# A change to a kernel

A Trainium2 kernel in Tile for eight cores. Each change is traced through the code before it is run; then its result is given, and at the end why.

## The inputs

From the reference program:

~~~python
D_MODEL = 1024
BATCH = 1
SEQ = 512
DEPTH = 1
D_SC = 512
SC_KERNEL = 3
D_POOL = 512
POOL_WINDOWS = (2, 4, 8, 16)
N_POOL_GROUPS = 4
POOL_GROUP = D_POOL // N_POOL_GROUPS
POOL_OUT_GROUP = D_MODEL // N_POOL_GROUPS
D_CONF = 512
CONF_KERNEL = 31
N_DIFF_HEADS = 4
DIFF_HEAD_DIM = 64
D_DIFF_QK = N_DIFF_HEADS * 2 * DIFF_HEAD_DIM
D_DIFF_V = N_DIFF_HEADS * 2 * DIFF_HEAD_DIM
Q_BLOCK = 128
N_BRANCHES = 4
N_IN = 3 * D_SC + D_POOL + 2 * D_CONF + 2 * D_DIFF_QK + D_DIFF_V + N_BRANCHES * D_MODEL
D_FF = 2816
FFN_KERNEL = 3
EPS = 1e-6
kernel_name = "hybrid_parallel_gated_mixers"
_first_inputs = setup_float32
_narrow_inputs = setup_float32
~~~

The reference program's inputs, by name, type and shape, before any split over the cores:

~~~text
x: bfloat16 [1, 512, 1024]
mix_norm: bfloat16 [1, 1024]
w_in: bfloat16 [1, 1024, 8704]
sc_conv: bfloat16 [1, 3, 512]
sc_out: bfloat16 [1, 512, 1024]
pool_w: bfloat16 [1, 4, 128, 256]
pool_scale: bfloat16 [1, 1024]
conf_conv: bfloat16 [1, 31, 512]
conf_conv_b: bfloat16 [1, 512]
conf_ln_g: bfloat16 [1, 512]
conf_ln_b: bfloat16 [1, 512]
conf_out: bfloat16 [1, 512, 1024]
q_norm: bfloat16 [1, 64]
k_norm: bfloat16 [1, 64]
lambda_q1: bfloat16 [1, 64]
lambda_k1: bfloat16 [1, 64]
lambda_q2: bfloat16 [1, 64]
lambda_k2: bfloat16 [1, 64]
diff_subln: bfloat16 [1, 128]
diff_out: bfloat16 [1, 512, 1024]
w_o: bfloat16 [1, 1024, 1024]
ffn_norm: bfloat16 [1, 1024]
ffn_up: bfloat16 [1, 1024, 5632]
ffn_conv: bfloat16 [1, 3, 5632]
ffn_down: bfloat16 [1, 2816, 1024]
~~~

## The kernel

This version passes the check below.

~~~python
import numpy as np
from concourse import bass, mybir
from concourse.libnrt import ArmIdentity
from concourse.kernels.custom_comms.operand import get_peer_info
BF = mybir.dt.bfloat16
FP16 = mybir.dt.float16
F32 = mybir.dt.float32
ALL = ("core_a", "core_b", "hbm")
Q4 = ("core_a", "core_b")
GROUP = [list(range(8))]
ACT = mybir.ActivationFunctionType
OP = mybir.AluOpType
EPS = 1e-6
NEG = -1e30
HALO = 32
OWN = 256
LOC = HALO + OWN
S = 512
def input_shard_spec():
    return {
        "sc_conv": (None, None, Q4),
        "sc_out": (None, None, Q4),
        "pool_w": (None, Q4, None, None),
        "pool_scale": (None, Q4),
        "conf_conv": (None, None, Q4),
        "conf_conv_b": (None, Q4),
        "conf_ln_g": (None, Q4),
        "conf_ln_b": (None, Q4),
        "conf_out": (None, None, Q4),
        "diff_out": (None, None, Q4),
        "ffn_down": (None, ALL, None),
    }
def _cores():
    return {a.logical: a.pa for a in (ArmIdentity(k, n=128) for k in range(128))}
def _bf16(a):
    import ml_dtypes
    return np.ascontiguousarray(a.astype(ml_dtypes.bfloat16))
def _masks():
    out = np.zeros((2, 128, 896), np.float32)
    row = np.arange(128)[:, None]
    for h in range(2):
        for c0, n, r0 in ((0, 384, 0), (384, 512, 128)):
            out[h, :, c0:c0 + 256] = 0.0 if h else -NEG
            out[h, :, c0 + 256:c0 + n] = np.where(np.arange(n - 256)[None] <= row + r0, 0.0, -NEG)
    return out
def _halo():
    out = np.ones((2, 96, 1), np.float32)
    out[0, 0:HALO] = 0.0
    return out
def _bands():
    out = np.zeros((8, 128, 512), np.float32)
    s = np.arange(128)[:, None]
    t = np.arange(128)[None, :]
    for g, w in enumerate((2, 4, 8, 16)):
        inside = (s <= t) & (s > t - w)
        edge = inside / np.minimum(t + 1, w) - (s == t)
        inner = inside / w - (s == t)
        before = (s - 128 > t - w) / w
        for h in range(2):
            o = out[2 * g + h]
            o[:, 0:128] = inner if h else edge
            o[:, 128:256] = inner
            o[:, 256:384] = before
            if h:
                o[0:HALO, 384:512] = before[128 - HALO:]
    return out
def kernel(tc, ins, outs):
    nc = tc.nc
    pid = nc.partition_id()
    q4 = nc.snap(pid // 2)
    half = nc.snap(pid % 2)
    E = mybir.EngineType
    with tc.sbuf_pool(name="sb", bufs=1) as pool, tc.psum_pool(name="ps", bufs=7) as psum:
        with tc.manual_schedule(engines={E.PE, E.DVE, E.Activation, E.Pool, E.SP}):
            _body(tc, nc, pool, psum, ins, outs, pid, q4, half)
def _body(tc, nc, pool, psum, ins, outs, pid, q4, half):
    def sb(shape, name, dt=BF, tag=None):
        return pool.tile(shape, dt, name=name, tag=tag or name)
    def ps():
        return psum.tile([128, 512], F32, name="ps", tag="ps")
    def psb(dt=BF):
        return psum.tile([128, 1024], dt, name="psb", tag="ps")
    mm, tr = nc.tensor.matmul, nc.tensor.transpose
    V, A, P = nc.vector, nc.scalar, nc.gpsimd
    AX = mybir.AxisListType.X
    I32 = mybir.dt.int32
    ident_d = nc.inline_tensor(_bf16(np.eye(128)), name="ident_c")
    masks_d = nc.inline_tensor(_bf16(_masks()), name="masks_c")
    bands_d = nc.inline_tensor(_bf16(_bands()), name="bands_c")
    halo_d = nc.inline_tensor(_halo(), name="halo_c")
    xw = sb([96, 3, 1024], "xw")
    ident = sb([128, 128], "ident")
    hm = sb([96, 1], "hm", F32)
    ones_bf = sb([128, 128], "ones_bf")
    V.memset(ones_bf[:], 1.0)
    ones_row = ones_bf[:].unsqueeze(1).broadcast_to([128, 4, 128])
    junk = sb([128, 1024], "junk")
    xin = ins["x"][0]
    nc.sync.dma_start(out=xw[:, 1, :], in_=xin[bass.ds(half * 256 + 64, 96), :])
    nc.gpsimd.dma_start(out=ident[:], in_=ident_d[:, :])
    nc.scalar.dma_start(out=xw[HALO:96, 0, :], in_=xin[bass.ds(half * 256, 64), :])
    A.activation(junk[:, 0:1], ones_bf[:, 0:1], ACT.Sqrt)
    nc.sync.dma_start(out=xw[0:HALO, 0, :], in_=xin[bass.ds(half * 224, HALO), :])
    nc.scalar.dma_start(out=xw[:, 2, :], in_=xin[bass.ds(half * 256 + 160, 96), :])
    nc.scalar.dma_start(out=hm[:], in_=halo_d[bass.ds(half, 1), :, :].rearrange("o p n -> (o p) n"))
    parB = sb([32, 128], "parB")
    V.memset(parB[:], 0.0)
    eps = sb([128, 1], "eps", F32)
    V.memset(eps[:], EPS)
    nhalf = sb([128, 2], "nhalf", F32)
    V.memset(nhalf[:], -0.5)
    qTz = sb([128, 2, 256], "qTz", FP16)
    V.memset(qTz[:], 0.0)
    parA = sb([8, 128], "parA")
    parC = sb([31, 128], "parC")
    parD = sb([10, 128], "parD")
    parK = sb([2, 128], "parK")
    fcv = sb([6, 352], "fcv")
    nc.gpsimd.dma_start(out=parC[:, :], in_=ins["conf_conv"][0])
    nc.gpsimd.dma_start(out=parA[:, :], in_=ins["mix_norm"][0].rearrange("(k p) -> k p", p=128))
    R = {n: i for i, n in enumerate(("conf_conv_b", "conf_ln_g", "conf_ln_b", "diff_subln",
                                     "lambda_q1", "lambda_k1", "lambda_q2", "lambda_k2", "sc_conv"))}
    def prow(eng, n, cols=128, c0=0, rows=1):
        src = ins[n][0] if rows > 1 else ins[n][:, :]
        return eng.dma_start(out=parB[R[n]:R[n] + rows, c0:c0 + cols], in_=src)
    for n in ("conf_conv_b", "lambda_q1", "lambda_k1", "lambda_q2", "lambda_k2"):
        prow(nc.gpsimd, n, 64 if n[0] == "l" else 128)
    chain = []
    def load(out, in_, depth=3):
        d = nc.sync.dma_start(out=out, in_=in_)
        if len(chain) >= depth:
            tc.add_manual_dep(d.ins, chain[-depth].ins.name, mybir.DependencyInfo(mybir.DependencyClass.Sync, mybir.DependencyReason.DATA), reason="pace")
        chain.append(d)
    wz_src = ins["w_in"][0][:, 0:4608].rearrange("(k p) (i q n) -> p k i q n", p=128, i=9, q=4)
    wz = sb([128, 8, 9, 128], "wz")
    slot = {"q": 0, "k": 1, "a": 2, "g": 3, "v": 4, "pool": 5, "b": 6, "c": 7, "x": 8}
    col = {"b": 0, "c": 1, "x": 2, "pool": 3, "a": 4, "g": 5, "q": 6, "k": 7, "v": 8}
    def load_z(n):
        load(out=wz[:, :, slot[n], :], in_=wz_src[:, :, col[n], bass.ds(q4, 1), :], depth=2 if n in "cxb" else 4)
    def wzt(n, k):
        return wz[:, k, slot[n], :]
    masks = sb([128, 896], "masks")
    bands = sb([128, 512], "bands")
    for n in ("q", "k", "g"):
        load_z(n)
    for d in range(2):
        nc.sync.dma_start(out=parK[0:1, 64 * d:64 * d + 64], in_=ins["q_norm"][:, :])
        nc.sync.dma_start(out=parK[1:2, 64 * d:64 * d + 64], in_=ins["k_norm"][:, :])
    for n in ("a", "v", "pool", "c"):
        load_z(n)
    nc.sync.dma_start(out=masks[:], in_=masks_d[bass.ds(half, 1), :, :].rearrange("o p n -> (o p) n"))
    load_z("x")
    load_z("b")
    wg = sb([128, 8, 4, 256], "wg")
    wg_src = ins["w_in"][0][:, 4608:8704].rearrange("(k p) (b q n) -> p k b q n", p=128, b=4, q=4)
    def load_g(b):
        for k in (0, 4):
            load(out=wg[:, k:k + 4, b, :], in_=wg_src[:, k:k + 4, b, bass.ds(q4, 1), :])
    load_g(1)
    nc.sync.dma_start(out=bands[:], in_=bands_d[bass.ds(pid, 1), :, :].rearrange("o p n -> (o p) n"))
    pw = sb([128, 256], "pw")
    nc.sync.dma_start(out=pw[:], in_=ins["pool_w"][0, 0])
    nc.sync.dma_start(out=parD[0:2, :], in_=ins["pool_scale"][0].rearrange("(a p) -> a p", p=128))
    nc.sync.dma_start(out=parD[2:10, :], in_=ins["ffn_norm"][0].rearrange("(k p) -> k p", p=128))
    fc_src = ins["ffn_conv"][0].rearrange("t (g n) -> t g n", g=2)
    wout = {}
    xo = sb([64, 1024], "xo")
    for t, (n, b) in enumerate((("sc_out", 0), ("conf_out", 2), ("diff_out", 3))):
        load_g(b)
        wout[n] = sb([128, 4, 256], n)
        load(out=wout[n][:], in_=ins[n][0].rearrange("(q p) n -> p q n", p=128))
        nc.sync.dma_start(out=fcv[2 * t:2 * t + 2, :], in_=fc_src[t, :, bass.ds(pid * 352, 352)])
    for h in range(2):
        nc.sync.dma_start(out=xo[h * 32:(h + 1) * 32, :], in_=ins["x"][0, bass.ds(pid * 32 + h * 256, 32), :])
    wo = sb([128, 8, 1024], "wo")
    wo_src = ins["w_o"][0].rearrange("(k p) n -> p k n", p=128)
    def load_wo(parts):
        for n, k in parts:
            load(out=wo[:, k:k + 4, n:n + 256], in_=wo_src[:, k:k + 4, n:n + 256], depth=3)
    wo_parts = [(n, k) for n in range(0, 1024, 256) for k in (0, 4)]
    load_wo(wo_parts[:6])
    wup = sb([128, 8, 2, 352], "wup")
    wup_src = ins["ffn_up"][0].rearrange("(k p) (g n) -> p k g n", p=128, g=2)
    FT = [(0, 128), (128, 128), (256, 96)]
    wdn = sb([128, 3, 1024], "wdn")
    def held(d, after):
        tc.add_manual_dep(d.ins, after.ins.name, mybir.DependencyInfo(mybir.DependencyClass.Sync, mybir.DependencyReason.DATA), reason="late")
    def load_wup(parts, after):
        for j, (g, k) in enumerate(parts):
            load(out=wup[:, k:k + 4, g, :], in_=wup_src[:, k:k + 4, g, bass.ds(pid * 352, 352)])
            if j == 0:
                held(chain[-1], after)
    def load_wdn(after):
        for i, (o, n) in enumerate(FT):
            load(out=wdn[0:n, i, :], in_=ins["ffn_down"][0, o:o + n, :])
            if i == 0:
                held(chain[-1], after)
    stall = sb([128, 8, 4], "stall", F32)
    gat = sb([128, 4, OWN], "gat")
    gsc = sb([128, 4, OWN], "gsc")
    gcf = sb([128, 4, OWN], "gcf")
    mrow = [sb([128, 8, 32], f"mrow{a}") for a in range(2)]
    kT = sb([128, 512], "kT", FP16)
    vpeer = sb([128, 2, 128], "vpeer")
    import contextlib
    es = contextlib.ExitStack()
    cc = es.enter_context(tc.collective(replica_groups=GROUP, shared_outs=[t[:] for t in (stall, gsc, gat, gcf, *mrow, kT, vpeer)], sems=9))
    cores = _cores()
    def to_peer(out, in_, sem):
        for arm in tc.SwitchCoreId([mybir.EngineType.Pool], n=128):
            to = get_peer_info(arm.pa, cores[arm.logical ^ 1])
            cc.remote_dma(out, in_, remote_sem=sem, local_sem=cc.sems[8], pid=to.peer_pid, routing_id=to.peer_routing_id, dma_engine_mask=to.peer_dma_mask)
    def to_row_half(g, sem):
        for arm in tc.SwitchCoreId([mybir.EngineType.Pool], n=128):
            q = arm.logical % 8 // 2
            to = [get_peer_info(arm.pa, cores[arm.logical ^ x]) for x in (2, 4, 6)]
            free, masks_ = 0xFFFF, [0, 0, 0]
            for i, n in ((1, 4), (2, 4), (0, 8)):
                for b in range(16):
                    if n and (to[i].peer_dma_mask & free) >> b & 1:
                        masks_[i] |= 1 << b
                        free &= ~(1 << b)
                        n -= 1
                assert n == 0
            cc.remote_dma_fused([bass.RemoteDMATransfer(dma_engine_mask=m, srcs=[g[:, q, :]], dsts=[bass.Dst(g[:, q, :], rid=t.peer_routing_id, pnc=t.peer_pid, write_sem=sem.sem)])
                                 for t, m in zip(to, masks_)], local_sem=cc.sems[8])
    REP = "R p f -> S p R f"
    def rsqrt_pool(out, ssum, mul, n):
        V.tensor_scalar(out, ssum, mul, EPS, OP.mult, OP.add)
        P.tensor_tensor(out, out, nhalf[0:out.shape[0], 0:n], OP.pow)
    warm = psum.tile([128, 512], F32, name="warm", tag="warm", bufs=1)
    def warm_up(n):
        for _ in range(n):
            mm(warm[:], ones_bf[:], ones_row, start=True, stop=True)
    warm_up(8)
    ident16 = sb([128, 128], "ident16", FP16)
    V.tensor_copy(ident16[:], ident[:])
    ppA = sb([128, 8], "ppA", F32)
    wcol = sb([128, 31], "wcol")
    parps = psb()
    tr(parps[:, 0:31], parC[:, :], ident[0:31, 0:31])
    tr(parps[:, 32:40], parA[:, :], ident[0:8, 0:8])
    warm_up(3)
    dconv = sb([128, 31, 128], "dconv")
    def diag_pool(j0, n):
        P.affine_select(dconv[:, j0:j0 + n, :], wcol[:, j0:j0 + n].unsqueeze(2).broadcast_to([128, n, 128]),
                        pattern=[[0, n], [1, 128]], compare_op=OP.is_equal, fill=0.0, base=0, channel_multiplier=-1)
    ssum = sb([128, 6], "ssum", F32)
    rstd = sb([128, 3], "rstd", F32)
    junk2 = sb([128, 512], "junk2")
    diag = sb([96, 3, 96], "diag", FP16)
    hL = sb([128, 8, LOC], "hL", FP16)
    hps = [ps() for _ in range(7)] + [warm]
    def squares(t):
        A.activation(junk[0:96, 0:512], xw[:, t, 0:512], ACT.Square, scale=1.0 / 32, accum_out=ssum[0:96, t:t + 1])
        V.tensor_tensor_reduce(junk2[0:96, :], xw[:, t, 512:], xw[:, t, 512:], 1.0 / 1024, EPS, OP.mult, OP.add, ssum[0:96, 3 + t:4 + t])
    def root(t):
        A.activation(rstd[0:96, t:t + 1], ssum[0:96, t:t + 1], ACT.Sqrt, bias=ssum[0:96, 3 + t:4 + t])
    def scaled_identity(t):
        V.reciprocal(rstd[0:96, t:t + 1], rstd[0:96, t:t + 1])
        if t == 0:
            V.tensor_scalar(diag[:, t, :], ident[0:96, 0:96], rstd[0:96, t:t + 1], hm[:, 0:1], OP.mult, OP.mult)
        else:
            V.tensor_scalar(diag[:, t, :], ident[0:96, 0:96], rstd[0:96, t:t + 1], None, OP.mult)
    def transpose_own(t):
        for k in range(8):
            mm(hps[k][:, t * 96:(t + 1) * 96], xw[:, t, k * 128:(k + 1) * 128], diag[:, t, :], start=True, stop=True)
    squares(1)
    root(1)
    squares(0)
    V.tensor_copy(wcol[:], parps[:, 0:31])
    V.tensor_copy(ppA[:], parps[:, 32:40])
    scaled_identity(1)
    root(0)
    squares(2)
    scaled_identity(0)
    root(2)
    scaled_identity(2)
    for t in (1, 0, 2):
        transpose_own(t)
        if t == 1:
            for k in range(6):
                mm(hps[k][:, LOC:LOC + 128], ones_bf[:], ones_bf[:], start=True, stop=True)
    diag_pool(0, 16)
    diag_pool(16, 15)
    prow(nc.gpsimd, "sc_conv", rows=3)
    for n in ("diff_subln", "conf_ln_g", "conf_ln_b"):
        prow(nc.gpsimd, n)
    for k in range(8):
        if k % 2 == 0:
            V.tensor_scalar(hL[:, k, :], hps[k][:, 0:LOC], ppA[:, k:k + 1], None, OP.mult)
        else:
            A.activation(hL[:, k, :], hps[k][:, 0:LOC], ACT.Copy, scale=ppA[:, k:k + 1])
    kq = ps()
    for t in range(2):
        for k in range(8):
            mm(kq[:, t * 256:(t + 1) * 256], hL[:, k, HALO + t * 128:HALO + (t + 1) * 128],
               wz[:, k, 0:2, :].rearrange("p a b -> p (a b)"), start=k == 0, stop=k == 7)
    ksq = sb([128, 512], "ksq")
    kss = sb([128, 8], "kss", F32)
    krs = sb([128, 8], "krs", F32)
    A.activation(junk[:, 0:1], ones_bf[:, 0:1], ACT.Tanh)
    A.activation(ksq[:], kq[:], ACT.Square)
    V.tensor_reduce(kss[:], ksq[:].rearrange("p (t d) -> p t d", d=64), AX, OP.add)
    aps, gps = ps(), ps()
    NC_ = OWN + 30
    for k in range(8):
        mm(gps[:, 0:NC_], wzt("g", k), hL[:, k, 2:LOC], start=k == 0, stop=k == 7)
    kgps = psb()
    tr(kgps[:, 0:2], parK[:], ident[0:2, 0:2])
    for k in range(8):
        mm(aps[:, 0:NC_], wzt("a", k), hL[:, k, 2:LOC], start=k == 0, stop=k == 7)
    th = sb([128, NC_], "th")
    A.activation(th[:], gps[:, 0:NC_], ACT.Tanh, scale=0.5)
    xv = sb([128, 8], "nx", F32)
    y = sb([128, 8], "ny", F32)
    t_ = sb([128, 8], "nt", F32)
    kqn = sb([128, 512], "kqn", FP16)
    yg = sb([128, NC_], "yg")
    kgc = sb([128, 2], "kgc", F32)
    kg = sb([128, 1], "kg", F32)
    V.tensor_scalar(xv[:], kss[:], 1.0 / 64, EPS, OP.mult, OP.add)
    V.tensor_scalar(t_[:].bitcast(I32), xv[:].bitcast(I32), 1, None, OP.logical_shift_right)
    V.tensor_scalar(y[:].bitcast(I32), t_[:].bitcast(I32), -1.0, float(0x5F3759DF), OP.mult, OP.add)
    NIT = 3
    for it in range(NIT):
        V.tensor_tensor(t_[:], y[:], y[:], OP.mult)
        V.scalar_tensor_tensor(t_[:], t_[:], -0.5, xv[:], OP.mult, OP.mult)
        V.scalar_tensor_tensor(krs[:] if it == NIT - 1 else y[:], t_[:], 1.5, y[:], OP.add, OP.mult)
        if it == 1:
            V.tensor_copy(kgc[:], kgps[:, 0:2])
    V.tensor_scalar(kg[:], kgc[:, 0:1], kgc[:, 1:2], -0.125, OP.mult, OP.mult)
    V.tensor_tensor(kqn[:].rearrange("p (t d) -> p t d", d=64), kq[:].rearrange("p (t d) -> p t d", d=64),
                    krs[:].unsqueeze(2).broadcast_to([128, 8, 64]), OP.mult)
    V.scalar_tensor_tensor(yg[:], th[:], 1.0, aps[:, 0:NC_], OP.add, OP.mult)
    vz = sb([128, 2, 2, 128], "vz")
    def vz_rows(i):
        v_ = ps()
        for t in range(2):
            for k in range(8):
                mm(v_[:, t * 128:t * 128 + 128], hL[:, k, HALO + t * 128:HALO + (t + 1) * 128], wz[:, k, 4 + i, :], start=k == 0, stop=k == 7)
        A.copy(vz[:, i, :, :], v_[:, 0:256].rearrange("p (t n) -> p t n", t=2))
    vz_rows(0)
    to_peer(vpeer[:], vz[:, 0, :, :], cc.sems[6])
    vz_rows(1)
    ktp = psb(FP16)
    for i in range(4):
        tr(ktp[:, i * 128:(i + 1) * 128], kqn[:, i * 128:(i + 1) * 128], ident16[:])
    cps = ps()
    for j in range(16):
        mm(cps[:, 0:OWN], dconv[:, j, :], yg[:, j:j + OWN], start=j == 0, stop=False)
    ktv = ktp[:, 0:512].rearrange("p (t qk n) -> p t qk n", t=2, qk=2)
    V.tensor_scalar(kT[:, 256:512].rearrange("p (t n) -> p t n", t=2), ktv[:, :, 1, :], kg[:, 0:1], None, OP.mult)
    V.tensor_copy(qTz[0:64, 0, :].rearrange("p (t n) -> p t n", t=2), ktv[0:64, :, 0, :])
    V.tensor_copy(qTz[64:128, 1, :].rearrange("p (t n) -> p t n", t=2), ktv[64:128, :, 0, :])
    to_peer(kT[:, 0:256], kT[:, 256:512], cc.sems[5])
    for j in range(16, 31):
        mm(cps[:, 0:OWN], dconv[:, j, :], yg[:, j:j + OWN], start=False, stop=j == 30)
    pp = sb([128, 32], "pp", F32)
    parps = psb()
    tr(parps[:, 0:32], parB[:], ident[0:32, 0:32])
    V.tensor_copy(pp[:], parps[:, 0:32])
    def par(n, i=0, p=128):
        return pp[0:p, R[n] + i:R[n] + i + 1]
    lp = sb([64, 2], "lp")
    V.tensor_tensor(lp[:, 0:1], par("lambda_q1", p=64), par("lambda_k1", p=64), OP.mult)
    V.tensor_tensor(lp[:, 1:2], par("lambda_q2", p=64), par("lambda_k2", p=64), OP.mult)
    yc2 = sb([128, 2 * OWN], "yc2")
    A.activation(yc2[:, 0:OWN], cps[:, 0:OWN], ACT.Identity, bias=par("conf_conv_b"), scale=0.5)
    A.activation(yc2[:, OWN:], yc2[:, 0:OWN], ACT.Square)
    def own(g):
        return g[:, bass.ds(q4, 1), :].rearrange("p o f -> p (o f)")
    ccps, cxps, cbps = ps(), ps(), ps()
    def sc_mm(p_, n, lo):
        for k in range(8):
            mm(p_[:, 0:LOC - lo], wzt(n, k), hL[:, k, lo:LOC], start=k == 0, stop=k == 7)
    sc_mm(ccps, "c", 30)
    c_sb = sb([128, 258], "c_sb")
    A.copy(c_sb[:], ccps[:, 0:258])
    lps = ps()
    mm(lps[:, 0:2], ones_bf[0:64, 0:128], lp[:], start=True, stop=True)
    le = sb([128, 2], "le", F32)
    A.activation(le[:], lps[:, 0:2], ACT.Exp)
    nlam = sb([128, 1], "nlam", F32)
    V.tensor_scalar(nlam[:], le[:, 1:2], le[:, 0:1], -0.2, OP.subtract, OP.add)
    hzp = ps()
    for k in range(8):
        mm(hzp[0:HALO, 0:128], hL[:, k, 0:HALO], wzt("pool", k), start=k == 0, stop=k == 7)
    zph = sb([HALO, 128], "zph")
    A.copy(zph[:], hzp[0:HALO, 0:128])
    stp = lps
    for i in range(4):
        mm(stp[:, 4 + i:5 + i], yc2[:, i * 128:(i + 1) * 128], ones_bf[:, 0:1], start=True, stop=True)
    st = sb([128, 4], "st", F32)
    V.tensor_copy(st[:], stp[:, 4:8])
    cc.wait_inc(cc.sems[5], 16, acquire=[kT[:, 0:256]])
    cc.remote_dma_broadcast_einops(stall[:], st[:], remote_sem=cc.sems[0], repeat=REP)
    sc_mm(cxps, "x", 30)
    tiles = ((0, 384), (1, 512))
    rl = sb([128, 4], "rl", F32)
    lsum = sb([128, 4], "lsum", F32)
    nmx = sb([128, 4], "nmx", F32)
    p_t = []
    for t, nk in tiles:
        for m in range(2):
            i = t * 2 + m
            sps = ps()
            mm(sps[:, 0:nk], qTz[:, m, t * 128:(t + 1) * 128], kT[:, 0:nk], start=True, stop=True)
            ns = sb([128, nk], f"ns{i}", F32)
            V.tensor_tensor_reduce(ns[:], masks[:, t * 384:t * 384 + nk], sps[:, 0:nk], 1.0, 3.0e38, OP.add, OP.min, nmx[:, i:i + 1])
            p = sb([128, nk], f"p{i}")
            A.activation(p[:], ns[:], ACT.Exp, bias=nmx[:, i:i + 1], scale=-1.0, accum_out=lsum[:, i:i + 1])
            p_t.append(p)
    a_sb = []
    def softmax_out(t, nk):
        V.reciprocal(rl[:, 2 * t:2 * t + 2], lsum[:, 2 * t:2 * t + 2])
        a1 = sb([128, nk], f"a1{t}")
        V.tensor_scalar(a1[:], p_t[2 * t][:], rl[:, 2 * t:2 * t + 1], None, OP.mult)
        a2 = sb([128, nk], f"a2{t}")
        V.tensor_scalar(a2[:], p_t[2 * t + 1][:], rl[:, 2 * t + 1:2 * t + 2], nlam[:, 0:1], OP.mult, OP.mult)
        a = sb([128, nk], f"a{t}")
        V.tensor_tensor(a[:], a1[:], a2[:], OP.add)
        a_sb.append(a)
    softmax_out(*tiles[0])
    softmax_out(*tiles[1])
    cc.wait_inc(cc.sems[6], 16, acquire=[vpeer[:]])
    cc.wait_inc(cc.sems[0], 16, acquire=[stall[:]])
    sc_mm(cbps, "b", 32)
    tot = sb([128, 4], "tot", F32)
    V.tensor_reduce(tot[:], stall[:].rearrange("p (q h) f -> p h f q", h=2)[:, bass.ds(half, 1), :, :], AX, OP.add)
    mv = sb([128, 6], "mv", F32)
    V.tensor_scalar(mv[:, 0:2], tot[:, 0:2], 1.0 / 512, None, OP.mult)
    V.tensor_tensor(mv[:, 2:4], mv[:, 0:2], mv[:, 0:2], OP.mult)
    V.scalar_tensor_tensor(mv[:, 2:4], tot[:, 2:4], 1.0 / 512, mv[:, 2:4], OP.mult, OP.subtract)
    rsqrt_pool(mv[:, 4:6], mv[:, 2:4], 1.0, 2)
    cx = sb([128, 258], "cx")
    V.tensor_tensor(cx[:], c_sb[:], cxps[:, 0:258], OP.mult)
    sc1 = sb([128, OWN], "sc1")
    V.tensor_scalar(sc1[:], cx[:, 2:258], par("sc_conv", 2), None, OP.mult)
    V.scalar_tensor_tensor(mv[:, 2:4], mv[:, 0:2], -1.0, mv[:, 4:6], OP.mult, OP.mult)
    dg = sb([128, 4, 128], "dg")
    for i in range(2):
        V.tensor_scalar(dg[:, i, :], ident[:], mv[:, 4 + i:5 + i], None, OP.mult)
        V.tensor_scalar(dg[:, 2 + i, :], ident[:], mv[:, 2 + i:3 + i], None, OP.mult)
    V.scalar_tensor_tensor(sc1[:], cx[:, 1:257], par("sc_conv", 1), sc1[:], OP.mult, OP.add)
    V.scalar_tensor_tensor(sc1[:], cx[:, 0:256], par("sc_conv", 0), sc1[:], OP.mult, OP.add)
    V.tensor_tensor(own(gsc), sc1[:], cbps[:, 0:OWN], OP.mult)
    to_row_half(gsc, cc.sems[1])
    sg = sb([128, 1], "sg", F32)
    V.tensor_scalar(sg[:], par("diff_subln"), 0.8, None, OP.mult)
    hgb = sb([128, 2], "hgb", F32)
    V.tensor_scalar(hgb[:], pp[:, R["conf_ln_g"]:R["conf_ln_g"] + 2], 0.5, None, OP.mult)
    def gate_mm(b, cols=(0, 1), gp=None):
        gp = gp or ps()
        for a in cols:
            for k in range(8):
                mm(gp[:, a * 256:(a + 1) * 256], wg[:, k, b, a * 128:(a + 1) * 128], hL[:, k, HALO:], start=k == 0, stop=k == 7)
        return gp
    tg = {}
    def gate_act(b, gp):
        t = sb([128, S], f"gt{b}")
        tg[b] = t
        return A.activation(t[:], gp[:], ACT.Tanh, scale=0.5)
    g1 = gate_mm(1)
    gate_act(1, g1)
    atps = []
    g0 = None
    for t, nk in tiles:
        atp = psb()
        for j in range(nk // 128):
            tr(atp[:, j * 128:(j + 1) * 128], a_sb[t][:, j * 128:(j + 1) * 128], ident[:])
        atps.append(atp)
        g0 = gate_mm(0, (t,), g0)
    aT = []
    for t, nk in tiles:
        at = sb([128, nk], f"aT{t}")
        A.copy(at[:], atps[t][:, 0:nk])
        aT.append(at)
    ops = ps()
    for t, nk in tiles:
        for j in range(nk // 128):
            mm(ops[:, t * 128:(t + 1) * 128], aT[t][:, j * 128:(j + 1) * 128], vpeer[:, j, :] if j < 2 else vz[:, 0, j - 2, :], start=j == 0, stop=j == nk // 128 - 1)
    mps = ps()
    mm(mps[:], ones_bf[:, 0:128], dg[:].rearrange("p a b -> p (a b)"), start=True, stop=True)
    oss = sb([128, 2], "oss", F32)
    ors = sb([128, 2], "ors", F32)
    ojk = sb([128, 128], "ojk")
    for t in range(2):
        A.activation(ojk[:], ops[:, t * 128:(t + 1) * 128], ACT.Square, accum_out=oss[:, t:t + 1])
    gate_act(0, g0)
    rsqrt_pool(ors[:], oss[:], 1.0 / 128, 2)
    ycn = sb([128, OWN], "ycn")
    V.tensor_tensor(ycn[:], yc2[:, 0:OWN], mps[:, 0:OWN], OP.mult)
    V.tensor_tensor(ycn[:], ycn[:], mps[:, OWN:], OP.add)
    on = sb([128, 2, 128], "on")
    for t in range(2):
        V.tensor_scalar(on[:, t, :], ops[:, t * 128:(t + 1) * 128], ors[:, t:t + 1], None, OP.mult)
    yt = sb([128, OWN], "yt")
    A.activation(yt[:], ycn[:], ACT.Tanh, bias=hgb[:, 1:2], scale=hgb[:, 0:1])
    ya = sb([128, OWN], "ya")
    V.tensor_scalar(ya[:], ycn[:], hgb[:, 0:1], hgb[:, 1:2], OP.mult, OP.add)
    V.scalar_tensor_tensor(own(gcf), yt[:], 1.0, ya[:], OP.add, OP.mult)
    to_row_half(gcf, cc.sems[3])
    pps = ps()
    mm(pps[:, 0:128], vz[:, 1, 0, :], bands[:, 0:128], start=True, stop=False)
    mm(pps[:, 0:128], zph[:], bands[0:HALO, 384:512], start=False, stop=True)
    mm(pps[:, 128:256], vz[:, 1, 1, :], bands[:, 128:256], start=True, stop=False)
    mm(pps[:, 128:256], vz[:, 1, 0, :], bands[:, 256:384], start=False, stop=True)
    g2 = gate_mm(2)
    gate_act(2, g2)
    upl = sb([128, OWN], "upl")
    A.copy(upl[:], pps[:, 0:256])
    ppD = sb([128, 16], "ppD", F32)
    fcw = sb([128, 3, 8], "fcw", F32)
    V.memset(fcw[:], 0.0)
    parps = psb()
    tr(parps[:, 0:10], parD[:], ident[0:10, 0:10])
    for i, (o, n) in enumerate(FT):
        tr(parps[0:n, 16 + i * 8:16 + i * 8 + 6], fcv[:, o:o + n], ident[0:6, 0:6])
    V.tensor_copy(ppD[:, 0:10], parps[:, 0:10])
    tpl = sb([128, S], "tpl")
    for a in range(2):
        V.tensor_scalar(tpl[:, a * 256:(a + 1) * 256], tg[1][:, a * 256:(a + 1) * 256], 1.0, ppD[:, a:a + 1], OP.add, OP.mult)
    g3 = gate_mm(3, (0,))
    otp = psb()
    for t in range(2):
        tr(otp[:, t * 128:(t + 1) * 128], on[:, t, :], ident[:])
    gate_mm(3, (1,), g3)
    uat_i = A.activation(own(gat), otp[:, 0:OWN], ACT.Copy, scale=sg[:, 0:1])
    wo_at = len(chain)
    load_wo(wo_parts[6:])
    held(chain[wo_at], uat_i)
    gate_act(3, g3)
    to_row_half(gat, cc.sems[2])
    for i, g in ((3, gcf), (1, gsc), (2, gat)):
        cc.wait_inc(cc.sems[i], 16, acquire=[g[:]])
    merged = sb([128, S], "merged")
    yps = ps()
    for a in range(2):
        mm(yps[:, a * 256:(a + 1) * 256], pw[:, a * 128:(a + 1) * 128], upl[:], start=True, stop=True)
    V.tensor_tensor(merged[:], tpl[:], yps[:], OP.mult)
    xTo = sb([128, 512], "xTo")
    xtp = psb()
    for k in range(8):
        tr(xtp[:, k * 64:(k + 1) * 64], xo[:, k * 128:(k + 1) * 128], ident[0:64, 0:64])
    load_wup(((0, 0), (1, 0)), A.copy(xTo[:], xtp[:, 0:512]))
    mb = [sb([128, S], f"mb{i}") for i in range(3)]
    branches = ((2, "conf_out", gcf), (0, "sc_out", gsc), (3, "diff_out", gat))
    A.activation(junk[:, 0:1], ones_bf[:, 0:1], ACT.Sqrt)
    def gated(i, a):
        b, n, g = branches[i]
        yps = ps()
        c = slice(a * 256, a * 256 + 256)
        for k in range(4):
            mm(yps[:, 0:256], wout[n][:, k, a * 128:(a + 1) * 128], g[:, k, :], start=k == 0, stop=k == 3)
        V.scalar_tensor_tensor(mb[i][:, c], tg[b][:, c], 1.0, yps[:, 0:256], OP.add, OP.mult)
    def add(i, a):
        c = slice(a * 256, a * 256 + 256)
        return V.tensor_tensor(merged[:, c], merged[:, c], mb[i][:, c], OP.add)
    gated(0, 0)
    gated(0, 1)
    add(0, 0)
    add(0, 1)
    gated(1, 0)
    add(1, 0)
    for a in range(2):
        gated(2, a)
        if a == 0:
            gated(1, 1)
        merged_i = add(2, a)
        cc.remote_dma_broadcast_einops(mrow[a][:], merged[:, a * 256:a * 256 + 256], remote_sem=cc.sems[4 + 3 * a], rearrange="R p (S f) -> S p R f")
        if a == 0:
            add(1, 1)
    load_wup(((0, 4), (1, 4)), merged_i)
    warm_up(3)
    for a in range(2):
        cc.wait_inc(cc.sems[4 + 3 * a], 16, acquire=[mrow[a][:]])
    cc.wait_inc(cc.sems[8], 80, acquire_for_writing=[gsc[:], gat[:], gcf[:], kT[:, 256:512], vz[:, 0, :, :]], block_collective=True)
    es.close()
    V.tensor_copy(fcw[:, 0:2, 0:6], parps[:, 16:32].rearrange("p (a b) -> p a b", b=8)[:, :, 0:6])
    V.tensor_copy(fcw[0:96, 2, 0:6], parps[0:96, 32:38])
    fch = sb([128, 3, 8], "fch", F32)
    V.tensor_scalar(fch[:], fcw[:], 0.5, None, OP.mult)
    x1 = sb([128, 512], "x1")
    x1s = sb([128, 512], "x1s")
    x1g = [sb([128, 8, 32], f"x1g{h}") for h in range(2)]
    rbo = sb([128, 64], "rbo")
    std = sb([128, 64], "std", F32)
    rball = sb([128, 512], "rball")
    h2T = [sb([128, 8, 256], f"h2T{h}", tag=("hL", "dconv")[h]) for h in range(2)]
    def by_half(t, h):
        return t.rearrange("p (k h f) -> p h k f", h=2, f=32)[:, h]
    with tc.collective(replica_groups=GROUP, shared_outs=[t[:] for t in h2T] + [rball[:]], sems=3) as cc:
        sps = ps()
        part = [[ps(), ps()] for _ in range(2)]
        xr = sb([128, 512], "xr", F32)
        def wo_mm(i, a):
            for n in range(4):
                for k in range(4):
                    mm(part[i][a][:, n * 64:(n + 1) * 64], wo[:, 2 * k + a, (4 * i + n) * 128:(4 * i + n + 1) * 128], mrow[a][:, 2 * k:2 * k + 2, :], start=k == 0, stop=k == 3)
        for i in range(2):
            wo_mm(i, 0)
            c = slice(i * 256, i * 256 + 256)
            V.scalar_tensor_tensor(xr[:, c], part[i][0][:, 0:256], 0.5, xTo[:, c], OP.mult, OP.add)
        for i in range(2):
            wo_mm(i, 1)
        def x1_part(h, i):
            c = slice(i * 256, i * 256 + 256)
            V.scalar_tensor_tensor(by_half(x1[:, c], h), by_half(part[i][1][:, 0:256], h), 0.5, by_half(xr[:, c], h), OP.mult, OP.add)
        def x1g_part(h, lo, hi):
            V.tensor_tensor(x1g[h][:, lo:hi], by_half(x1[:], h)[:, lo:hi], ppD[:, 2 + lo:2 + hi].unsqueeze(2).broadcast_to([128, hi - lo, 32]), OP.mult)
        for i in range(2):
            x1_part(0, i)
            x1g_part(0, 4 * i, 4 * i + 4)
        cc.remote_dma_broadcast_einops(h2T[0][:], x1g[0][:], remote_sem=cc.sems[0], repeat="R p k f -> S p k (R f)")
        A.activation(by_half(x1s[:], 0), by_half(x1[:], 0), ACT.Square)
        x1_part(1, 0)
        x1_part(1, 1)
        A.activation(by_half(x1s[:], 1), by_half(x1[:], 1), ACT.Square)
        x1g_part(1, 0, 8)
        warm_up(4)
        for n in range(8):
            mm(sps[:, 0:64], ones_bf[:, 0:128], x1s[:, n * 64:(n + 1) * 64], start=n == 0, stop=n == 7)
        A.activation(std[:], sps[:, 0:64], ACT.Sqrt, bias=eps[:, 0:1], scale=1.0 / 1024)
        A.activation(junk[:, 0:1], ones_bf[:, 0:1], ACT.Tanh)
        with nc.allow_low_precision(reason="the root is in float32, only the factor is rounded to bf16"):
            rbo_i = V.reciprocal(rbo[:], std[:])
        cc.remote_dma_broadcast_einops(rball[:], rbo[:], remote_sem=cc.sems[2], repeat="R p f -> S p (R f)")
        cc.remote_dma_broadcast_einops(h2T[1][:], x1g[1][:], remote_sem=cc.sems[1], repeat="R p k f -> S p k (R f)")
        load_wdn(rbo_i)
        for t, m in ((h2T[0], 0), (rball, 2), (h2T[1], 1)):
            cc.wait_inc(cc.sems[m], 16, acquire=[t[:]])
    warm_up(2)
    late = sb([128, 9216], "late", tag="wz")
    h2 = late[:, 0:8 * 514].rearrange("p (k t) -> p k t", k=8)
    pieces = [(0, 0, 4), (0, 4, 4), (1, 0, 4), (1, 4, 2), (1, 6, 2)]
    NP = len(pieces)
    rc = [sb([128, 8, nb, 32], f"rc{q}") for q, (h, b0, nb) in enumerate(pieces)]
    resw = [sb([32, 8192], f"res{h}", tag=("wg", "wo")[h]) for h in range(2)]
    res = [resw[h][:, b0 * 1024:(b0 + nb) * 1024].rearrange("p (r c) -> p r c", r=8) for h, b0, nb in pieces]
    es = contextlib.ExitStack()
    cc = es.enter_context(tc.collective(replica_groups=GROUP, shared_outs=[t[:] for t in rc + resw], sems=2 * NP + 1))
    V.memset(h2[:, :, 0:2], 0.0)
    def norm_rows(h):
        for k in range(8):
            eng = V if h == 0 or k > 5 else P
            eng.tensor_tensor(h2[:, k, 2 + h * 256:258 + h * 256].rearrange("p (r f) -> p r f", r=8), h2T[h][:, k, :].rearrange("p (r f) -> p r f", r=8),
                              rball[:].rearrange("p (r h f) -> p h r f", r=8, h=2)[:, h], OP.mult)
    act = [sb([128, 3, 256], f"act{h}") for h in range(2)]
    u0 = sb([128, 2, 258], "u0")
    V.memset(u0[:, :, 0:2], 0.0)
    def up_mm(i, h):
        o, n = FT[i]
        u = [ps(), ps()]
        raw = (i, h) == (0, 0)
        for g, k in [(g, k) for k in range(8) for g in range(2)] if raw else [(g, k) for g in range(2) for k in range(8)]:
            rhs = h2T[0][:, k, :] if raw else h2[:, k, h * 256:h * 256 + 258]
            mm(u[g][0:n, 0:256 if raw else 258], wup[:, k, g, o:o + n], rhs, start=k == 0, stop=k == 7)
        if not raw:
            return [u[g][0:n, 0:258] for g in range(2)]
        norm_rows(0)
        for g in range(2):
            V.tensor_tensor(u0[0:n, g, 2:].rearrange("p (r f) -> p r f", f=32), u[g][0:n, 0:256].rearrange("p (r f) -> p r f", f=32),
                            rball[0:n].rearrange("p (r h f) -> p h r f", r=8, h=2)[:, 0], OP.mult)
        return [u0[0:n, g, :] for g in range(2)]
    order = [(i, h) for h in range(2) for i in range(3)]
    live = {}
    def value(j, tap, start=False):
        i, h = order[j]
        n, v, src = FT[i][1], live[j]["v"], live[j]["u"][0]
        if tap == 2:
            A.activation(v[0:n, :], src[:, 2:258], ACT.Copy, scale=fch[0:n, i, 4:5])
        else:
            V.scalar_tensor_tensor(v[0:n, :], src[:, tap:tap + 256], fch[0:n, i, 2 * tap:2 * tap + 1], v[0:n, :], OP.mult, OP.add)
    def gates(j):
        i, h = order[j]
        n, src = FT[i][1], live[j]["u"][1]
        for tap in (2, 0, 1):
            A.activation(live[j][tap][0:n, :], src[:, tap:tap + 256], ACT.Copy, scale=fcw[0:n, i, 2 * tap + 1:2 * tap + 2])
    def gate_add(j, tap):
        n, w = FT[order[j][0]][1], live[j][2]
        V.tensor_tensor(w[0:n, :], w[0:n, :], live[j][tap][0:n, :], OP.add)
    def tanh_of(j):
        n = FT[order[j][0]][1]
        A.activation(live[j]["t"][0:n, :], live[j]["v"][0:n, :], ACT.Tanh)
    def glu(j):
        i, h = order[j]
        n, t, v = FT[i][1], live[j]["t"], live[j]["v"]
        V.scalar_tensor_tensor(t[0:n, :], t[0:n, :], 1.0, v[0:n, :], OP.add, OP.mult)
    def product(j, eng):
        i, h = order[j]
        n = FT[i][1]
        eng.tensor_tensor(act[h][0:n, i, :], live[j]["t"][0:n, :], live[j][2][0:n, :], OP.mult)
    last = len(order) - 1
    for j, (i, h) in enumerate(order):
        live[j] = {m: sb([128, 256], f"c{m}{i}{h}", tag=f"c{m}{i}") for m in ("v", "t", 0, 1, 2)}
        live[j]["u"] = up_mm(i, h)
        value(j, 2)
        if j:
            tanh_of(j - 1)
            gate_add(j - 1, 0)
        gates(j)
        value(j, 1)
        if j:
            gate_add(j - 1, 1)
        if j == last:
            value(j, 0)
            glu(j - 1)
        elif j:
            glu(j - 1)
            value(j, 0)
        else:
            value(j, 0)
            norm_rows(1)
        if j:
            product(j - 1, P)
    tanh_of(last)
    gate_add(last, 0)
    gate_add(last, 1)
    glu(last)
    product(last, V)
    dn = [late[:, 4128 + h * 2048 + b0 * 256:4128 + h * 2048 + (b0 + nb) * 256].rearrange("p (a n) -> p a n", a=nb) for h, b0, nb in pieces]
    def down_mm(q):
        h, b0, nb = pieces[q]
        dps = []
        per = nb // 2
        for b in range(2):
            dp = ps()
            for a in range(per):
                n8 = b0 + b * per + a
                for i, (o, n) in enumerate(FT):
                    mm(dp[:, a * 256:(a + 1) * 256], wdn[0:n, i, n8 * 128:(n8 + 1) * 128], act[h][0:n, i, :], start=i == 0, stop=i == 2)
            dps.append(dp)
        per *= 256
        o = dn[q].rearrange("p a n -> p (a n)")
        A.copy(o[:, 0:per], dps[0][:, 0:per])
        V.tensor_copy(o[:, per:], dps[1][:, 0:per])
        cc.remote_dma_broadcast_einops(rc[q][:], dn[q], remote_sem=cc.sems[q], rearrange="R p a (S f) -> S p R a f")
    out_v = outs[0][0].rearrange("(h r f) n -> h f r n", h=2, r=8)
    fo = [sb([32, 1024], f"fo{h}") for h in range(2)]
    os_ = {}
    def part_sum(q):
        h, b0, nb = pieces[q]
        cc.wait_inc(cc.sems[q], 16, acquire=[rc[q][:]])
        op = ps()
        c = nb * 32
        mm(op[:, 0:c], ident[:], x1[:].rearrange("p (k h f) -> p h k f", k=8, h=2)[:, h, b0:b0 + nb, :], start=True, stop=False)
        for r in range(8):
            mm(op[:, 0:c], ident[:], rc[q][:, r, :, :], start=False, stop=r == 7)
        os_[q] = sb([128, c], f"os{q}")
        V.tensor_copy(os_[q][:], op[:, 0:c])
    def part_rows(q):
        h, b0, nb = pieces[q]
        rp = psb()
        c = nb * 128
        for a in range(nb):
            tr(rp[0:32, a * 128:(a + 1) * 128], os_[q][:, a * 32:(a + 1) * 32], ident[:])
        f = fo[h][:, b0 * 128:b0 * 128 + c]
        if q in (0, 2):
            A.copy(f, rp[0:32, 0:c])
        else:
            V.tensor_copy(f, rp[0:32, 0:c])
        for arm in tc.SwitchCoreId([mybir.EngineType.Pool], n=128):
            r = arm.logical % 8
            to = get_peer_info(arm.pa, cores[arm.logical - r])
            m = to.peer_dma_mask
            while m.bit_count() > 8:
                m &= m - 1
            cc.remote_dma(res[q][:, r, :], f, remote_sem=cc.sems[NP + q], local_sem=cc.sems[2 * NP], pid=to.peer_pid, routing_id=to.peer_routing_id, dma_engine_mask=m)
    def store(q):
        h, b0, nb = pieces[q]
        cc.wait_inc(cc.sems[NP + q], 64, acquire=[res[q]])
        eng = nc.sync if q % 2 == 0 else nc.scalar
        eng.dma_start(out=out_v[h][:, :, b0 * 128:(b0 + nb) * 128], in_=res[q])
    for q in range(NP):
        down_mm(q)
    part_sum(0)
    part_sum(1)
    part_rows(0)
    part_rows(1)
    part_sum(2)
    part_sum(3)
    part_rows(2)
    part_rows(3)
    part_sum(4)
    part_rows(4)
    cc.wait_inc(cc.sems[2 * NP], 8 * NP, acquire_for_writing=[f[:] for f in fo], block_collective=True)
    with tc.If(pid == 0):
        for q in range(NP):
            store(q)
    es.close()
~~~

## The check

Each version is built for the chip and then run in the instruction-level simulator with its race detector on. The run must end, and the outputs must be finite and agree with the reference within bounds. A version can fail by a data race, a semaphore race, a deadlock, NaN or inf, wrong values, a read of memory that it has not written, or a refusal by the build. The simulator fills memory that was never written with NaN and refuses most reads of bytes that still belong to an earlier tile. Tile gives a tile its slot at its first write; tiles of one tag take their slots in the order in which the code first writes them, while other ready work may be reordered; a deadlock over slots is found when the kernel is built. The race detector takes semaphore waits and drains, with what follows from them, as order. Queue order serves between TensorE's matmuls and transposes, except in the row-tile case below; on another engine it does not order a compute instruction's write after an earlier compute instruction's read, whatever the distance. It also counts as data races, when nothing orders them, two engines on one PSUM bank and 32-partition quadrant, reads included; two matmuls from different row tiles of one tiling mode into one bank and quadrant; and two Pool instructions in which different Q7 cores both read or both write the same 16 partitions, the cores being counted from each operand's start partition. A wait on an engine's compute instruction covers its earlier compute instructions. Most reads of SBUF or PSUM bytes last written under another tensor's name are refused, padding included.

## Change 1, to the kernel above

~~~diff
--- before.py
+++ after.py
@@ -737,54 +737,36 @@
         V.tensor_copy(o[:, per:], dps[1][:, 0:per])
         cc.remote_dma_broadcast_einops(rc[q][:], dn[q], remote_sem=cc.sems[q], rearrange="R p a (S f) -> S p R a f")
     out_v = outs[0][0].rearrange("(h r f) n -> h f r n", h=2, r=8)
-    fo = [sb([32, 1024], f"fo{h}") for h in range(2)]
-    os_ = {}
-    def part_sum(q):
+    fo = {}
+    def part_rows(q):
         h, b0, nb = pieces[q]
         cc.wait_inc(cc.sems[q], 16, acquire=[rc[q][:]])
         op = ps()
         c = nb * 32
-        mm(op[:, 0:c], ident[:], x1[:].rearrange("p (k h f) -> p h k f", k=8, h=2)[:, h, b0:b0 + nb, :], start=True, stop=False)
+        mm(op[0:c, 0:128], x1[:].rearrange("p (k h f) -> p h k f", k=8, h=2)[:, h, b0:b0 + nb, :], ident[:], start=True, stop=False)
         for r in range(8):
-            mm(op[:, 0:c], ident[:], rc[q][:, r, :, :], start=False, stop=r == 7)
-        os_[q] = sb([128, c], f"os{q}")
-        V.tensor_copy(os_[q][:], op[:, 0:c])
-    def part_rows(q):
-        h, b0, nb = pieces[q]
-        rp = psb()
-        c = nb * 128
-        for a in range(nb):
-            tr(rp[0:32, a * 128:(a + 1) * 128], os_[q][:, a * 32:(a + 1) * 32], ident[:])
-        f = fo[h][:, b0 * 128:b0 * 128 + c]
-        if q in (0, 2):
-            A.copy(f, rp[0:32, 0:c])
-        else:
-            V.tensor_copy(f, rp[0:32, 0:c])
+            mm(op[0:c, 0:128], rc[q][:, r, :, :], ident[:], start=False, stop=r == 7)
+        fo[q] = sb([c, 128], f"fo{q}")
+        (V.tensor_copy if q % 2 == 0 else A.copy)(fo[q][:], op[0:c, 0:128])
         for arm in tc.SwitchCoreId([mybir.EngineType.Pool], n=128):
             r = arm.logical % 8
             to = get_peer_info(arm.pa, cores[arm.logical - r])
-            m = to.peer_dma_mask
-            while m.bit_count() > 8:
-                m &= m - 1
-            cc.remote_dma(res[q][:, r, :], f, remote_sem=cc.sems[NP + q], local_sem=cc.sems[2 * NP], pid=to.peer_pid, routing_id=to.peer_routing_id, dma_engine_mask=m)
+            engines = [b for b in range(16) if to.peer_dma_mask >> b & 1][:8]
+            cc.remote_dma_fused([bass.RemoteDMATransfer(dma_engine_mask=sum(1 << b for b in engines[a::nb]), srcs=[fo[q][a * 32:(a + 1) * 32, :]],
+                                                        dsts=[bass.Dst(res[q][:, r, a * 128:(a + 1) * 128], rid=to.peer_routing_id, pnc=to.peer_pid, write_sem=cc.sems[NP + q].sem)])
+                                 for a in range(nb)], local_sem=cc.sems[2 * NP])
     def store(q):
         h, b0, nb = pieces[q]
         cc.wait_inc(cc.sems[NP + q], 64, acquire=[res[q]])
         eng = nc.sync if q % 2 == 0 else nc.scalar
         eng.dma_start(out=out_v[h][:, :, b0 * 128:(b0 + nb) * 128], in_=res[q])
-    for q in range(NP):
+    for q in range(4):
         down_mm(q)
-    part_sum(0)
-    part_sum(1)
     part_rows(0)
-    part_rows(1)
-    part_sum(2)
-    part_sum(3)
-    part_rows(2)
-    part_rows(3)
-    part_sum(4)
-    part_rows(4)
-    cc.wait_inc(cc.sems[2 * NP], 8 * NP, acquire_for_writing=[f[:] for f in fo], block_collective=True)
+    down_mm(4)
+    for q in range(1, NP):
+        part_rows(q)
+    cc.wait_inc(cc.sems[2 * NP], 8 * NP, acquire_for_writing=[f[:] for f in fo.values()], block_collective=True)
     with tc.If(pid == 0):
         for q in range(NP):
             store(q)
~~~

### Trace

1. The hunk, in its order.
- `fo` changes from two `[32, 1024]` tiles to a dict, and `os_` with `part_sum` is gone.
- `part_rows(q)` now waits on `cc.sems[q]`, takes one `ps()` tile `op`, and runs nine matmuls into `op[0:c, 0:128]`. Data is the stationary operand and `ident` the moving one.
- A new tile `fo{q}` of `[c, 128]` bf16 takes the result, by VectorE for even q and ScalarE for odd q.
- The send becomes one `remote_dma_fused` of nb transfers, onto `sems[NP + q]` remotely and `sems[2 * NP]` locally.
- The loops become down 0 to 3, rows 0, down 4, rows 1 to 4. The final wait stays `8 * NP`, over `fo.values()`.

2. Is the result transposed correctly? A matmul gives `lhsT.T @ rhs`. For q=0: nb=4, c=128, h=0, b0=0. `x1[...][:, 0, 0:4, :]` is [128, 4, 32] with steps 64 and 1; column 32a+f is block a, row f. Against `ident` the output at partition 32a+f, column p is x1[p, a, f]. The eight `rc[0][:, r, :, :]`, also [128, 4, 32], add onto it. For q=3: h=1, b0=4, nb=2, c=64, so the output is [64, 128]. The old code formed [p, (a f)] and transposed each block, giving the same element at row f, column a*128+p. Sending `fo[q][a*32:(a+1)*32, :]` to `res[q][:, r, a*128:(a+1)*128]` puts it exactly there. For q=4: b0=6, and `res[4]` starts at 6*1024 with 2048 columns, 256 per r; a=1 ends at 256. In bounds.

3. Does rounding change? Before, the fp32 sum was rounded to bf16 in `os` and then moved exactly. Now the same nine products with ones and zeros accumulate in fp32 in the same order, and one copy rounds to bf16. All operands are bf16: `x1`, `rc[q]` and `ident`. Values stay the same.

4. Are the matmuls legal? K is 128 partitions, M is 128 or 64, N is 128. The output of 128 fp32 columns is 512 bytes, inside one bank. The stationary operand starts at partition 0, and its partitions come from dim 0. The `x1` stationary has two free dims, [64, 4] and [1, 32]. The former code took the same view as the moving operand and wrote a 2-D output from it, so the size match across dims is at least accepted there. No earlier line in this kernel uses a two-dim stationary operand. The Trainium skill's TensorE page says Fast Weight Load cuts a 128-column weight into four chunks of 32, "packed or strided"; this view is four runs of 32, each contiguous, though 64 apart. The page gives no rule that refuses it and none that admits it by name, so a small build risk stays open.

5. Accumulation bits: the first matmul has `start=True` and the other eight `False`, all on the same partitions and columns, in a tile with no second group. The Trainium skill's PSUM page says the first clears the whole bank over the written quadrants; nothing else lives in that bank. For M=64, quadrants 0 and 1 are fully written, and the copy reads only `op[0:64, 0:128]`. No unwritten bytes are read.

6. Bank conflicts: each `op` is its own tile, read by just one engine, after its matmuls. Row tiles do not differ, since K=128 throughout. `dps[0]` and `dps[1]` in `down_mm` are separate tiles as before.

7. Can the PSUM slots lock? Seven slots. Downs 0 to 3 take eight tiles; the eighth needs the slot of an earlier one, drained by `A.copy` or `V.tensor_copy` queued before it. Then `op` 0, two tiles for down 4, and `op` 1 to 4 come: four single tiles instead of two per piece. Each new tile waits on copies that stand earlier in every queue. The `u` tiles of `up_mm` had their last reads in `gates`, `value` and the last products, before `down_mm(0)`. No cycle.

8. Cross-core order: can `part_rows(0)` before `down_mm(4)` hang? Rows 0 wait for 16 on `sems[0]`, coming from every core's broadcast in `down_mm(0)`. On each core that broadcast precedes any wait of this phase. The send of `fo[0]` needs only the copy of `op`; broadcast 4 follows it on Pool and needs `down_mm(4)`, which follows rows 0 on TensorE. Rows 4 need broadcast 4 of all cores, each of which needs only rows 0. The chain runs forward. Broadcasting after a wait in one collective also occurs with `stall` after `sems[5]`.

9. Remote semaphore counts. `engines` takes the lowest eight set bits; the old loop kept eight by clearing the lowest, and its wait of 64 = 8 senders * 8 shows every mask has at least eight.
- nb=4: `engines[a::4]` gives 2 each, 4*2=8.
- nb=2: `engines[a::2]` gives 4 each, 2*4=8.

Eight cores give 64 on `sems[NP + q]`, as `store` waits. That a fused transfer counts its mask bits is shown by `to_row_half`: masks of 4, 4 and 8, with receivers waiting for 16.

10. Local count: the first collective waits for 80 = two `to_peer` of 16 plus three fused of 16, so a fused send adds the bits of all its masks. Here that is 8 per q, five pieces, 40 = `8 * NP`. Each full total is needed for its wait, so no partial mix of increments satisfies it.

11. Is the fused form usable here? Masks in one call are disjoint by the stride slices. Sources are [32, 128] at partitions 0, 32, 64, 96; destinations are [32, 128] at partition 0; both are SBUF and dim 0 walks partitions. Among the new uses are several transfers to one core, and core 0 sending to itself. The old `remote_dma` already sent to itself with the same peer fields. The builder's body is not printed, so any further restriction cannot be decided.

12. Ownership of bytes: `fo[q]` is written whole, `[c, 128]` from `op[0:c, 0:128]`, and all c rows are sent. `res[q]` receives r = 0..7, all a, so 8*nb*128 columns on 32 partitions: complete before `store`. Senders differ in r, transfers in a; no overlap. `rc[q]` reads stand after their `acquire`. `fo[q]` has its own tag and is never rewritten.

13. Space shrinks: old `fo` 2*2048 plus `os` 3*256+2*128 = 5120 bytes; new 5*256 = 1280 bytes per partition.

14. Weighing: data placement, counts, slots and order all close. The riskiest new access is the fused send to one core; it closes on 4*2 = 2*4 = 8 against the waits of 64 and 40. What remains is a possible build refusal over the two-dim stationary view or the fused form, with no printed line for it. The forecast is a pass.

Verdict before the run: it passes the check (chance of passing: 80 in 100).

### Result

The version was refused by the build.

~~~text
AssertionError: matmul: the stationary operand (lhsT) lowers to [[512, 128], [64, 4], [1, 32]], which must be a [K, M] pattern with exactly one free dimension (got 3 dims including the partition dim); slice or rearrange lhsT so its free dims merge (the compiler back end: "RHS AP can only have one free dimension")
~~~

## Trying a fix

The build allows a stationary operand one free dimension. Its pattern [[512, 128], [64, 4], [1, 32]] is the `x1` view for h=0, b0=0, nb=4: 128 partitions, blocks 64 elements apart because the halves alternate, runs of 32. Since 64 is not 32, the two free dimensions cannot merge. Change 1 made this view the first argument of the opening matmul; before, it was the moving operand. Step 4 left this risk open. Every q has the slip, since nb is 4 or 2. The repair needs each half's blocks adjacent; a packed copy supplies that and keeps the nine-matmul form. The slices of `rc[q]` have steps 32 and 1 and do merge; they are written flat as well.

~~~diff
--- before.py
+++ after.py
@@ -739,4 +739,7 @@
     out_v = outs[0][0].rearrange("(h r f) n -> h f r n", h=2, r=8)
     fo = {}
+    x1h = [sb([128, 256], f"x1h{h}") for h in range(2)]
+    for h in range(2):
+        V.tensor_copy(x1h[h][:].rearrange("p (k f) -> p k f", k=8), by_half(x1[:], h))
     def part_rows(q):
         h, b0, nb = pieces[q]
@@ -744,7 +747,7 @@
         op = ps()
         c = nb * 32
-        mm(op[0:c, 0:128], x1[:].rearrange("p (k h f) -> p h k f", k=8, h=2)[:, h, b0:b0 + nb, :], ident[:], start=True, stop=False)
+        mm(op[0:c, 0:128], x1h[h][:, b0 * 32:(b0 + nb) * 32], ident[:], start=True, stop=False)
         for r in range(8):
-            mm(op[0:c, 0:128], rc[q][:, r, :, :], ident[:], start=False, stop=r == 7)
+            mm(op[0:c, 0:128], rc[q][:, r, :, :].rearrange("p a f -> p (a f)"), ident[:], start=False, stop=r == 7)
         fo[q] = sb([c, 128], f"fo{q}")
         (V.tensor_copy if q % 2 == 0 else A.copy)(fo[q][:], op[0:c, 0:128])
~~~

All nine stationary operands now have one contiguous free dimension of 128 or 64 elements, and the bf16 copy changes no value. The two tiles add 2*512 = 1024 bytes per partition, less than the 3840 that change 1 freed, and their own tags share no slot. Semaphore counts stay as they were. The main remaining risk is a fault that the build stop hid, above all in the fused send of several transfers to one core. Chance of passing: 80 in 100.

The patched version passed the check.

In the opening matmul's call the `x1` view is the second argument, the stationary operand, and not the first, which is the output. The run confirms that the packed `x1h` cures the fault for the check, and that the fused send of several transfers to one core is accepted; the patched version was not run on a chip. It adds two VectorE copies, queued before those of `down_mm`, and 1024 bytes per partition, and gives up no part of the change. Whether `rc[q]` needed its flattening was not run alone.

## Why change 1 failed

The rule comes from the build: outside DoubleRow, a stationary operand is a [K, M] pattern, so everything after the partition dimension must reduce to one step and one count. Two free dimensions with counts above one, as here, reduce to one only where the outer step equals the inner count times the inner step. Before the change the same view of `x1` was the moving operand, which that refusal does not concern, and `ident[:]`, a plain square, was the stationary one.

On a chip. The build refuses this version, so no program exists and nothing reaches a chip.

The trace in hindsight. Step 4 went wrong. It noted that "No earlier line in this kernel uses a two-dim stationary operand", described the view as "each contiguous, though 64 apart", and still left only "a small build risk". The words "packed or strided" on the Trainium skill's TensorE page describe how Fast Weight Load reads its chunks, which is a different matter from how many free dimensions the operand's pattern may have.

The stationary slices of the passing kernel each reduce to one free step, for example `wout[n][:, k, a * 128:(a + 1) * 128]`, while views of several dimensions such as `ones_row` stand as moving operands. The swap of roles was the change to test.

Step 13 holds: three `os` tiles of 256 bytes and two of 128 make 1024, and with 4096 for the two old `fo` tiles that is its 5120. Step 7 wrongly counts the last products among the reads of the `u` tiles: `product` reads only SBUF tiles, and this does not touch the slots. Step 14 wrongly weighed the fused send as riskier than the operand; the patched version keeps that send unchanged and passed.

To carry over. When a change gives a matmul a new stationary operand, as a swap of operands does, write out that operand's steps and check that its free dimensions merge into one; a strided view that serves as the moving operand may not serve as lhsT.
